# A change to a kernel

A Trainium2 kernel in Tile. Each change is traced through the code before it is run; then its result is given, and at the end why.

## The inputs

From the reference program:

~~~python
D_MODEL = 1024
BATCH = 1
SEQ = 256
DEPTH = 1
MIX_WIDTH = D_MODEL
MOBA_WIDTH = MIX_WIDTH // 2
MOBA_HEAD_DIM = 64
MOBA_HEADS = MOBA_WIDTH // MOBA_HEAD_DIM
MOBA_BLOCK = 256
MOBA_TOPK = 3
QUERY_CHUNK = 128
GDN_WIDTH = MIX_WIDTH - MOBA_WIDTH
GDN_HEAD_DIM = 128
GDN_HEADS = GDN_WIDTH // GDN_HEAD_DIM
GDN_CONV = 4
GDN_CHUNK = 64
IN_SPLITS = (MOBA_WIDTH,) * 4 + (GDN_WIDTH,) * 4 + (GDN_HEADS, GDN_HEADS)
IN_WIDTH = sum(IN_SPLITS)
RMS_EPS = 1e-6
NEG_INF = -1e30
kernel_name = "hymba_moba_gated_deltanet_sandwich"
_drawn_inputs = setup_inputs
def setup_inputs(seed: int = 0) -> dict:
    key = jax.random.key(seed)
    ks = jax.random.split(key, 9)
    f32 = jnp.float32
    x = jax.random.normal(ks[0], (BATCH, SEQ, D_MODEL), f32)
    norm_pre_w = 1.0 + 0.05 * jax.random.normal(ks[1], (DEPTH, D_MODEL), f32)
    w_in = jax.random.normal(ks[2], (DEPTH, D_MODEL, IN_WIDTH), f32) * D_MODEL ** -0.5
    conv_w = jax.random.normal(ks[3], (DEPTH, GDN_CONV, 3 * GDN_WIDTH), f32) * GDN_CONV ** -0.5
    a_log = jnp.log(jax.random.uniform(ks[4], (DEPTH, GDN_HEADS), f32, minval=1.0, maxval=16.0))
    dt = jnp.exp(jax.random.uniform(ks[5], (DEPTH, GDN_HEADS), f32,
                                    minval=math.log(1e-3), maxval=math.log(1e-1)))
    dt_bias = dt + jnp.log(-jnp.expm1(-dt))
    gdn_norm_w = 1.0 + 0.05 * jax.random.normal(ks[6], (DEPTH, GDN_HEAD_DIM), f32)
    w_out = jax.random.normal(ks[7], (DEPTH, MIX_WIDTH, D_MODEL), f32) * MIX_WIDTH ** -0.5
    norm_post_w = 1.0 + 0.05 * jax.random.normal(ks[8], (DEPTH, D_MODEL), f32)
    return {"x": x, "norm_pre_w": norm_pre_w, "w_in": w_in, "conv_w": conv_w,
            "a_log": a_log, "dt_bias": dt_bias, "gdn_norm_w": gdn_norm_w,
            "w_out": w_out, "norm_post_w": norm_post_w}
def setup_inputs(seed=0):
    import zlib
    import numpy as np
    out = dict(_drawn_inputs(seed))
    spreads = {}
    factors = {}
    for name, (base, spread) in spreads.items():
        noise = np.random.default_rng([zlib.crc32(name.encode()), seed]).standard_normal(out[name].shape)
        drawn = base * np.exp(spread * noise) if base else spread * noise
        out[name] = __import__('jax').numpy.asarray(drawn.astype(out[name].dtype))
    for name, factor in factors.items():
        out[name] = (out[name] * factor).astype(out[name].dtype)
    return out
~~~

## The kernel

This version passes the check below. Parts that the changes do not touch are left out, as marked.

~~~python
from contextlib import ExitStack
import concourse.bass as bass
import concourse.tile as tile
from concourse import mybir
from concourse._compat import with_exitstack
F32 = mybir.dt.float32
F32R = mybir.dt.float32r
BF16 = mybir.dt.bfloat16
I32 = mybir.dt.int32
AF = mybir.ActivationFunctionType
OP = mybir.AluOpType
AX = mybir.AxisListType
P = 128
T = 256
NT = T // P
D = 1024
KT = D // P
HA = 8
DA = 64
HG = 4
DG = 128
PIECE = 256
EPS = 1e-6
NEG = -1e30
BASE = 16
NB = P // BASE
RAW_BUFS = 4
HL_BUFS = 5
BANKS = 8
class Buf:
    def __init__(self, pool, tag, shape, dtype, name, prev):
        self.pool, self.tag, self.shape, self.dtype, self.name = pool, tag, list(shape), dtype, name
        self.prev, self.ap, self.touched, self.left, self.closed = prev, None, [], 0, False
    def view(self):
        return View(self, [(0, n) for n in self.shape], list(range(len(self.shape))), ())
class View:
    def __init__(self, buf, box, dims, steps):
        self.buf, self.box, self.dims, self.steps = buf, box, dims, steps
    def __getitem__(self, idx):
        idx = idx if isinstance(idx, tuple) else (idx,)
        box, dims = self.box, self.dims
        if dims is not None:
            if any(i is None for i in idx):
                dims = None
            else:
                box, dims = list(box), []
                for n, d in enumerate(self.dims):
                    lo, hi = box[d]
                    i = idx[n] if n < len(idx) else slice(None)
                    if isinstance(i, slice):
                        a, b, _ = i.indices(hi - lo)
                        box[d] = (lo + a, lo + b)
                        dims.append(d)
                    else:
                        box[d] = (lo + i, lo + i + 1)
        return View(self.buf, box, dims, self.steps + (lambda ap: ap[idx],))
    def rearrange(self, pattern, **kw):
        return View(self.buf, self.box, None, self.steps + (lambda ap: ap.rearrange(pattern, **kw),))
    def to_broadcast(self, shape):
        return View(self.buf, self.box, None, self.steps + (lambda ap: ap.to_broadcast(shape),))
    def bitcast(self, dtype):
        return View(self.buf, self.box, None, self.steps + (lambda ap: ap.bitcast(dtype),))
    def sized(self, n):
        v = View(self.buf, self.box, None, self.steps)
        v.n = n
        return v
    def size(self):
        n = getattr(self, "n", 1)
        if n > 1:
            return n
        for lo, hi in self.box[1:]:
            n *= hi - lo
        return n
    def resolve(self):
        ap = self.buf.ap
        for s in self.steps:
            ap = s(ap)
        return ap
def _overlap(a, b):
    return all(x[0] < y[1] and y[0] < x[1] for x, y in zip(a, b))
class Op:
    __slots__ = ("n", "eng", "call", "args", "kw", "cost", "table", "preds", "succs", "bufs", "start", "end", "pin", "late", "boost")
class Queue:
    def __init__(self, plan, eng, real):
        self._plan, self._eng, self._real = plan, eng, real
    def __getattr__(self, name):
        return lambda *a, **k: self._plan.record(self._eng, self._real, name, a, k)
class Plan:
    LAT = {
        "pe": {"pe": 0, "dve": 200, "act": 200, "pool": 250, "dma": 1250},
        "dve": {"pe": 165, "dve": 127, "act": 200, "pool": 160, "dma": 1250},
        "act": {"pe": 220, "dve": 145, "act": 150, "pool": 170, "dma": 1250},
        "pool": {"pe": 110, "dve": 70, "act": 110, "pool": 102, "dma": 1250},
        "dma": {"pe": 1200, "dve": 1000, "act": 1000, "pool": 1000, "dma": 0},
    }
    TABLE = {AF.Exp: "exp", AF.Silu: "silu", AF.Sqrt: "sqrt"}
    def __init__(self):
        self.ops, self.slots, self.counts, self.boost = [], {}, {}, 0
    def tile(self, pool, shape, dtype, name, tag=None, bufs=1):
        tag = tag or name
        n = self.counts.get(tag, 0)
        self.counts[tag] = n + 1
        slot = f"{tag}_{n % bufs}"
        buf = Buf(pool, slot, shape, dtype, name, self.slots.get(slot))
        self.slots[slot] = buf
        return buf.view()
    def bank(self, shape, name):
        return Buf(None, None, shape, F32, name, None).view()
    def record(self, eng, real, name, args, kw):
        op = Op()
        op.n, op.eng, op.args, op.kw = len(self.ops), eng, args, kw
        op.call = getattr(real, name)
        views = [a for a in list(args) + list(kw.values()) if isinstance(a, View)]
        outs = [a for a in (args[0] if args else None, kw.get("out"), kw.get("accum_out")) if isinstance(a, View)]
        op.pin, op.late, cost = kw.pop("pin", False), kw.pop("late", False), kw.pop("cost", None)
        op.boost = self.boost
        op.table = None
        if eng == "act":
            op.table = self.TABLE.get(args[2] if len(args) > 2 else None)
        if len(args) > 3 and args[3] == OP.pow:
            kw["pow"] = True
        op.cost = cost or self.cost(eng, name, views, kw)
        kw.pop("pow", None)
        op.preds, op.succs, op.bufs = {}, [], []
        whole = name == "matmul" and not (kw["start"] and kw["stop"])
        for v in views:
            w = any(v is o for o in outs)
            b = v.buf
            at = [(0, n) for n in b.shape] if w and whole else v.box
            assert not b.closed, b.name
            if w and b.prev is not None:
                for o, _, _ in b.prev.touched:
                    op.preds[o] = True
                b.prev.closed = True
            for o, box, ow in b.touched:
                if o is not op and (w or ow) and _overlap(box, at):
                    op.preds[o] = True
            b.touched.append((op, at, w))
            if b not in op.bufs:
                op.bufs.append(b)
        self.ops.append(op)
    @staticmethod
    def cost(eng, name, views, kw):
        if not views:
            return 1300
        n = max(v.size() for v in views if v.dims is not None or v is views[0] or hasattr(v, "n"))
        psum = any(v.buf.tag is None for v in views[1:])
        if eng == "pe":
            n = views[0].size()
            if name == "transpose":
                return max(25, 2.5 + n / 1.2)
            m, dt = views[1].size(), views[1].buf.dtype
            c = max(25 if dt == BF16 else 0.79 * m, 2.5 + n / 2.4)
            return 2 * c if dt == F32 else c
        if eng == "dve":
            if name == "tensor_reduce":
                n = max(v.size() for v in views)
            ap = 60 * (name == "tensor_scalar" and len(views) > 2 or name == "scalar_tensor_tensor" and n > 64)
            if name in ("tensor_copy", "tensor_scalar") and not psum:
                return 66 + ap + 0.53 * n
            return 66 + ap + 1.05 * n + (7 * n if name == "reciprocal" else 0)
        if eng == "act":
            return (51 if psum else 94) + 0.833 * n + 94 * sum(isinstance(kw.get(k), View) for k in ("scale", "bias", "accum_out"))
        if eng == "pool":
            if name == "tensor_tensor":
                return 300 + 165 * n if kw.get("pow") else 148 + (1.67 if len(views[0].buf.shape) == 4 else 2.1) * n
            return 30 + 0.85 * n if name == "memset" else 175 + 3.5 * n if n < 16 else 150 + 1.0 * n
        v = views[0]
        return max(60, (v.box[0][1] - v.box[0][0]) * v.size() * 4 / 360)
    def run(self, rank, banks, reverse=False):
        ops = self.ops
        left = {}
        for op in ops:
            left[op] = len(op.succs if reverse else op.preds)
            op.start = op.end = None
        for op in ops:
            for b in op.bufs:
                b.left = len({o for o, _, _ in b.touched})
                b.held = 0.0
        ready = {e: [] for e in ("pe", "dve", "act", "pool", "dma")}
        free = dict.fromkeys(ready, 700.0)
        free["dma"], free["pe"] = 1750.0, 1140.0
        at = {}
        def release(op):
            t = 0.0
            for p in op.succs if reverse else op.preds:
                a, b = (op, p) if reverse else (p, op)
                t = max(t, p.end + self.LAT[a.eng][b.eng])
            at[op] = t
            ready[op.eng].append(op)
        for op in ops:
            if not left[op]:
                release(op)
        bank_free = [0.0] * BANKS
        table = None
        for _ in range(len(ops)):
            best = None
            for e, todo in ready.items():
                cand = []
                for op in todo:
                    t = max(at[op], free[e])
                    if e != "pe":
                        t = max([t] + [b.held for b in op.bufs if b.tag is None])
                    need = [b for b in op.bufs if b.tag is None and b.ap is None] if banks else ()
                    if need:
                        if not bank_free:
                            continue
                        t = max(t, min(bank_free))
                    cand.append((t, op))
                if not cand:
                    continue
                t0 = min(c[0] for c in cand)
                t, op = min(
                    (c for c in cand if c[0] <= t0 + 1),
                    key=lambda c: (-1e9 if c[1].pin else 1e9 if c[1].late else rank[c[1]] - c[1].boost + (5000 if e == "act" and c[1].table not in (None, table) else 0), c[1].n),
                )
                if best is None or t < best[0]:
                    best = (t, op)
            t, op = best
            if banks:
                for b in op.bufs:
                    if b.tag is None and b.ap is None:
                        f = min(bank_free)
                        bank_free.remove(f)
                        b.ap = True
            op.start = t
            c = op.cost
            if op.eng == "pe" and t < COLD and not reverse:
                c *= 2
            if op.eng == "act" and op.table not in (None, table):
                table = op.table
                c += 1300
            op.end = t + c
            free[op.eng] = op.end
            ready[op.eng].remove(op)
            if op.eng != "pe":
                for b in op.bufs:
                    if b.tag is None:
                        b.held = op.end + 30
            if banks:
                for b in op.bufs:
                    b.left -= 1
                    if b.tag is None and not b.left:
                        bank_free.append(max(o.end for o, _, _ in b.touched) + 100)
            for s in op.preds if reverse else op.succs:
                left[s] -= 1
                if not left[s]:
                    release(s)
        for op in ops:
            for b in op.bufs:
                b.ap = None
        return max(op.end for op in ops)
    def order(self):
        for op in self.ops:
            for p in op.preds:
                p.succs.append(op)
        rank = {op: op.n for op in self.ops}
        best = None
        for _ in range(ROUNDS):
            span = self.run(rank, True)
            if best is None or span < best[0]:
                best = (span, {op: (not op.pin, op.start, op.n) for op in self.ops})
            back = self.run({op: -op.end for op in self.ops}, False, reverse=True)
            rank = {op: back - op.end for op in self.ops}
        self.span, self.best = best
        return sorted(self.ops, key=best[1].get)
    def emit(self, psum):
        todo = self.order()
        for op in self.ops:
            for b in op.bufs:
                b.left = len({o for o, _, _ in b.touched})
        open_banks = list(range(BANKS))
        for op in todo:
            for b in op.bufs:
                if b.ap is None:
                    if b.tag is None:
                        b.closed = open_banks.pop(0)
                        full = psum.tile([P, 512], F32, tag=f"bank{b.closed}", name=b.name)
                        n = 1
                        for s in b.shape[1:]:
                            n *= s
                        ap = full[:, :n]
                        if len(b.shape) == 3:
                            ap = ap.rearrange("p (a b) -> p a b", a=b.shape[1])
                        b.ap = ap
                    else:
                        b.ap = b.pool.tile(b.shape, b.dtype, tag=b.tag, name=b.name)
            args = [a.resolve() if isinstance(a, View) else a for a in op.args]
            kw = {k: a.resolve() if isinstance(a, View) else a for k, a in op.kw.items()}
            op.call(*args, **kw)
            for b in op.bufs:
                b.left -= 1
                if b.tag is None and not b.left:
                    open_banks.append(b.closed)
ROUNDS = 4
XSQ = -4000
WARM = 22
COLD = 6900
@with_exitstack
def tile_hybrid(
    ctx: ExitStack,
    tc: tile.TileContext,
    x: bass.AP,
    norm_pre_w: bass.AP,
    w_in: bass.AP,
    conv_w: bass.AP,
    a_log: bass.AP,
    dt_bias: bass.AP,
    gdn_norm_w: bass.AP,
    w_out: bass.AP,
    norm_post_w: bass.AP,
    out: bass.AP,
):
    nc = tc.nc
    ctx.enter_context(tc.manual_schedule())
    sb = ctx.enter_context(tc.tile_pool(name="sb", bufs=1))
    psum = ctx.enter_context(tc.tile_pool(name="ps", bufs=1, space=bass.MemoryType.PSUM))
    plan = Plan()
    V, A, PE, G = (Queue(plan, e, r) for e, r in
                   (("dve", nc.vector), ("act", nc.scalar), ("pe", nc.tensor), ("pool", nc.gpsimd)))
    SP, AQ = Queue(plan, "dma", nc.sync), Queue(plan, "dma", nc.scalar)
    def const(shape, name, dtype=F32):
        return plan.tile(sb, shape, dtype, name)
    def tmp(tag, shape, name, dtype=F32, bufs=2):
        return plan.tile(sb, shape, dtype, name, tag=tag, bufs=bufs)
    def sl(tag, shape, name, dtype=F32):
        return plan.tile(sb, shape, dtype, name, tag=tag)
    bank = plan.bank
    w_cols = w_in[0].rearrange("(kt p) n -> p kt n", p=P)
    A.preload_act_table_set("exp_and_others", pin=True)
    svp = const([KT, P], "svp")
    sv = const([49, P], "sv")
# ... lines 333 to 335 left out
    av_raw = plan.tile(sb, [P, KT, PIECE], F32, "raw_av0", tag="raw", bufs=RAW_BUFS)
    for half in range(2):
        for t in range(NT):
            cs = slice(half * D // 2, (half + 1) * D // 2)
            SP.dma_start(xs[t][:, cs], x[0, t * P : (t + 1) * P, cs], pin=True)
        if half == 0:
            SP.dma_start(svp, norm_pre_w[0].rearrange("(c p) -> c p", p=P), pin=True)
        for k in range(0, KT // 4 if half == 0 else KT, 2):
            if half == 0 or k:
                SP.dma_start(av_raw[:, k : k + 2, :], w_cols[:, k : k + 2, 1024 : 1024 + PIECE], pin=True)
    SP.dma_start(sv[0:48, :], conv_w[0].rearrange("j (c p) -> (j c) p", p=P), pin=True)
    SP.dma_start(sv[48:49, :], gdn_norm_w, pin=True)
    SP.dma_start(alog, a_log[0].partition_broadcast(P), pin=True)
    SP.dma_start(dtb, dt_bias[0].partition_broadcast(P), pin=True)
    def load_piece(c0, name, parts=1):
        raw = plan.tile(sb, [P, KT, PIECE], F32, name, tag="raw", bufs=RAW_BUFS)
        n = KT // parts
        for i in range(parts):
            SP.dma_start(raw[:, i * n : (i + 1) * n, :], w_cols[:, i * n : (i + 1) * n, c0 : c0 + PIECE])
        return raw
    wz = const([P, 512], "wz", BF16)
    V.memset(wz, 0.0, pin=True)
    pz = bank([P, 512], "ps_warm")
    for i in range(WARM):
        PE.matmul(pz[:, :256], wz[:, :P], wz[:, :256], start=True, stop=True, late=True)
    ident = const([P, P], "ident")
    G.memset(ident, 1.0)
    G.affine_select(out=ident, in_=ident, pattern=[[1, P]], compare_op=OP.is_equal,
                    fill=0.0, base=0, channel_multiplier=-1)
    identb = const([P, P], "identb", BF16)
    V.tensor_copy(identb, ident)
    ones = const([P, P], "ones")
    G.memset(ones, 1.0)
    onesr = const([P, P], "onesr", F32R)
    V.tensor_copy(onesr, ones)
    triu = const([P, P], "triu")
    G.affine_select(out=triu, in_=ones, pattern=[[1, P]], compare_op=OP.is_ge,
                    fill=0.0, base=0, channel_multiplier=-1)
    cmask = const([P, P], "cmask", BF16)
    G.memset(cmask, 0.0)
    G.affine_select(out=cmask, in_=cmask, pattern=[[1, P]], compare_op=OP.is_ge,
                    fill=NEG, base=0, channel_multiplier=-1)
    blk = const([P, NB, BASE], "blk")
    G.memset(blk, 1.0)
    G.affine_select(out=blk, in_=blk, pattern=[[-BASE, NB], [0, BASE]], compare_op=OP.is_ge,
                    fill=0.0, base=0, channel_multiplier=1)
    G.affine_select(out=blk, in_=blk, pattern=[[BASE, NB], [0, BASE]], compare_op=OP.is_ge,
                    fill=0.0, base=BASE - 1, channel_multiplier=-1)
    blkr = const([P, P], "blkr", F32R)
    V.tensor_copy(blkr, blk.rearrange("p b c -> p (b c)"))
    blks = const([P, NB, BASE], "blks")
    G.affine_select(out=blks, in_=blk, pattern=[[BASE, NB], [1, BASE]], compare_op=OP.is_gt,
                    fill=0.0, base=0, channel_multiplier=-1)
    emod = const([P, BASE], "emod")
    V.tensor_reduce(emod, ident.rearrange("p (b k) -> p k b", k=BASE), op=OP.add, axis=AX.X)
    nl = P // (2 * BASE)
    lvl = const([P, nl, 2, BASE], "lvl")
    G.memset(lvl[:, :, 0, :], 0.0)
    G.memset(lvl[:, :, 1, :], 1.0)
    G.affine_select(out=lvl[:, :, 1, :], in_=lvl[:, :, 1, :], pattern=[[-2 * BASE, nl], [0, BASE]],
                    compare_op=OP.is_ge, fill=0.0, base=0, channel_multiplier=1)
    G.affine_select(out=lvl[:, :, 1, :], in_=lvl[:, :, 1, :], pattern=[[2 * BASE, nl], [0, BASE]],
                    compare_op=OP.is_ge, fill=0.0, base=BASE - 1, channel_multiplier=-1)
    bias0 = const([P, P + T], "bias0")
    G.iota(bias0[:, :P], pattern=[[1, P]], base=0, channel_multiplier=-1,
           allow_small_or_imprecise_dtypes=True)
    G.affine_select(out=bias0[:, :P], in_=bias0[:, :P], pattern=[[-1, P]], compare_op=OP.is_ge,
                    fill=NEG, base=0, channel_multiplier=1)
    G.iota(bias0[:, P:], pattern=[[1, T]], base=-P, channel_multiplier=-1,
           allow_small_or_imprecise_dtypes=True)
    G.affine_select(out=bias0[:, P:], in_=bias0[:, P:], pattern=[[-1, T]], compare_op=OP.is_ge,
                    fill=NEG, base=P, channel_multiplier=1)
    slopes = [2.0 ** -(h + 1) for h in range(HA)]
    qscale = const([P, HA // 2], "qscale")
# ... lines 410 to 416 left out
    def raise_to(y, x, e, shape):
        n = 1
        for d in shape[1:]:
            n *= d
        ev = power[e][:, :n]
        if len(shape) == 3:
            ev = ev.rearrange("p (a b) -> p a b", a=shape[1])
        G.tensor_tensor(y, x, ev, OP.pow)
    def columns(rows, n, name):
        ps = bank([P, n], f"ps_{name}")
        PE.transpose(ps, rows, ident[:n, :n])
        c = const([P, n], name)
        V.tensor_copy(c, ps)
        return c
# ... lines 431 to 443 left out
    plan.boost = XSQ
# ... lines 445 to 450 left out
    plan.boost = 0
# ... lines 452 to 462 left out
    rb2 = rb[:, None, :].to_broadcast([P, 2, T])
    def split_into(raw_ap, hi_ap, lo_ap, eng=V):
        A.activation(hi_ap, raw_ap, AF.Copy)
        eng.tensor_tensor(lo_ap, raw_ap, hi_ap, OP.subtract)
    def hl_tiles(shape, name):
        return [plan.tile(sb, shape, F32R, f"{name}_{p}", tag=p, bufs=HL_BUFS) for p in ("hi", "lo")]
    def proj_piece(c0, name):
        raw = load_piece(c0, f"raw_{name}")
        ps = bank([P, 2, T], f"ps_{name}")
        for c in range(2):
            hi, lo = hl_tiles([P, KT, P], f"{name}{c}")
            split_into(raw[:, :, c * P : (c + 1) * P], hi, lo)
            for k in range(KT):
                PE.matmul(ps[:, c, :], hi[:, k, :], hhi[:, k, :], start=(k == 0), stop=False)
                PE.matmul(ps[:, c, :], hi[:, k, :], hlo[:, k, :], start=False, stop=False)
                PE.matmul(ps[:, c, :], lo[:, k, :], hhi[:, k, :], start=False, stop=(k == KT - 1))
        return ps
    va = const([P, NT, HA * DA], "va")
    ba = const([P, NT, 2 * HG], "ba")
    for hh in range(2):
        n = PIECE + 2 * HG * hh
        raw = av_raw
        if hh:
            raw = plan.tile(sb, [P, KT, n], F32, f"raw_av{hh}", tag="raw", bufs=RAW_BUFS)
# ... lines 487 to 490 left out
        banks = [bank([P, n], f"ps_av{hh}_{t}") for t in range(NT)]
# ... lines 492 to 508 left out
    plan.boost = 30000
    GS = [P, NT, HG]
    def gt(name):
        return const(GS, name)
    bet = gt("bet")
    A.activation(bet, ba[:, :, :HG], AF.Exp, scale=-1.0)
    V.tensor_scalar(bet, bet, 1.0, None, op0=OP.add)
    V.reciprocal(bet, bet)
    ea = const([P, HG], "ea")
    A.activation(ea, alog, AF.Exp)
    xa = gt("xa")
    V.tensor_tensor(xa, ba[:, :, HG:], dtb[:, None, :].to_broadcast(GS), OP.add)
    ab = gt("ab")
    A.activation(ab, xa, AF.Abs)
    A.activation(ab, ab, AF.Exp, scale=-1.0)
    s2 = gt("s2")
    V.tensor_scalar(s2, ab, 2.0, None, op0=OP.add)
    V.reciprocal(s2, s2)
    V.tensor_tensor(s2, s2, ab, OP.mult)
# ... lines 528 to 531 left out
    for n in (15, 13, 11, 9, 7, 5, 3):
        V.scalar_tensor_tensor(acc, acc, 2.0 / n, z2, op0=OP.add, op1=OP.mult)
    V.scalar_tensor_tensor(acc, acc, 2.0, s2, op0=OP.add, op1=OP.mult)
    V.scalar_tensor_tensor(acc, xa, 0.0, acc, op0=OP.max, op1=OP.add)
    gneg = gt("gneg")
    V.tensor_tensor(gneg, acc, ea[:, None, :].to_broadcast(GS), OP.mult)
    gg = [const(GS, f"gg{i}", F32R) for i in range(2)]
    V.tensor_scalar(gg[0], gneg, -1.0, None, op0=OP.mult)
    V.scalar_tensor_tensor(gg[1], gneg, -1.0, gg[0], op0=OP.mult, op1=OP.subtract)
    HB = [P, HG, P]
    ngc = gt("ngc")
    egc = gt("egc")
    dT = []
    for t in range(NT):
        pc = bank([P, HG], f"ps_gc{t}")
        PE.matmul(pc, triu, gneg[:, t, :], start=True, stop=True)
        V.tensor_copy(ngc[:, t, :], pc)
        A.activation(egc[:, t, :], ngc[:, t, :], AF.Exp, scale=-1.0)
        pr = bank(HB, f"ps_gr{t}")
        d = sl(f"dT{t}", HB, f"dT{t}")
        PE.matmul(pr, identb, cmask[:, None, :].to_broadcast(HB), start=True, stop=False)
        for i in range(2):
            gu = sl(f"gu{i}", HB, f"gu{t}{i}", F32R)
            G.tensor_tensor(gu, triu[:, None, :].to_broadcast(HB), gg[i][:, t, :, None].to_broadcast(HB), OP.mult, cost=1003)
            PE.matmul(pr, onesr, gu, start=False, stop=(i == 1))
        for h in range(HG):
            A.activation(d[:, h, :], pr[:, h, :], AF.Exp, bias=ngc[:, t, h : h + 1])
        dT.append(d)
    plan.boost = 0
    def conv_proj(group, dst, name):
        for half in range(2):
            ps = proj_piece(2048 + group * 512 + half * PIECE, f"{name}{half}")
            xr = tmp("convx", [P, 2, T], f"x_{name}{half}")
            V.tensor_tensor(xr, ps, rb2, OP.mult)
            y = tmp("convy", [P, 2, T], f"y_{name}{half}")
            for c in range(2):
                ct = group * 4 + half * 2 + c
                A.activation(y[:, c, :], xr[:, c, :], AF.Copy, scale=cols[:, 36 + ct : 37 + ct])
                for j in (2, 1, 0):
                    sft = 3 - j
                    V.scalar_tensor_tensor(y[:, c, sft:], xr[:, c, : T - sft],
                                           cols[:, j * 12 + ct : j * 12 + ct + 1], y[:, c, sft:],
                                           op0=OP.mult, op1=OP.add)
            A.activation(dst[:, half * 2 : half * 2 + 2, :], y, AF.Silu)
    def token_major(src, t, name):
        ps = bank(HB, f"ps_{name}{t}")
        for h in range(HG):
            PE.transpose(ps[:, h, :], src[:, h, t * P : (t + 1) * P], ident)
        return ps
    def sumsq(src, name):
        m = gt(f"m_{name}")
        pss = []
        for t in range(NT):
            ps = token_major(src, t, f"t{name}")
            pss.append(ps)
            for h in range(HG):
                jk = tmp("sqj", [P, P], f"sq_{name}{t}{h}")
                A.activation(jk, ps[:, h, :], AF.Square, accum_out=m[:, t, h : h + 1])
        V.tensor_scalar(m, m, EPS, None, op0=OP.add)
        return m, pss
    kT = sl("s0", [P, HG, T], "kT")
# ... lines 593 to 602 left out
    for t in range(NT):
        ts = slice(t * P, (t + 1) * P)
        pk = bank(HB, f"ps_kk{t}")
        b = sl(f"bT{t}", HB, f"bT{t}")
        for h in range(HG):
            PE.matmul(pk[:, h, :], kT[:, h, ts], kT[:, h, ts], start=True, stop=True)
        for h in range(HG):
            V.scalar_tensor_tensor(b[:, h, :], pk[:, h, :], dd[:, t, h : h + 1], dT[t][:, h, :],
                                   op0=OP.mult, op1=OP.mult)
        bT.append(b)
    kdec = sl("kdec", HB, "kdec")
    V.tensor_tensor(kdec, ktok[0], dT[0][:, :, P - 1 : P].to_broadcast(HB), OP.mult)
    NH = NT * HG
    CB = [P, HG, NB, BASE]
    cmp_ = const([P, NH, BASE], "cmp")
    ghi = const([P, NH, BASE], "ghi", F32R)
    glo = const([P, NH, BASE], "glo", F32R)
    wc = const([P, NH, BASE], "wc")
    gb = []
    for t in range(NT):
        hs = slice(t * HG, (t + 1) * HG)
        eb = emod[:, None, :].to_broadcast([P, HG, BASE])
        ms = sl(f"ms{t}", CB, f"msk{t}")
        G.tensor_tensor(ms, bT[t].rearrange("p h (b c) -> p h b c", b=NB), blks[:, None].to_broadcast(CB), OP.mult, cost=1225)
        V.tensor_reduce(cmp_[:, hs, :], ms.rearrange("p h b c -> p h c b"), op=OP.add, axis=AX.X)
        V.scalar_tensor_tensor(cmp_[:, hs, :], cmp_[:, hs, :], -1.0, eb, op0=OP.mult, op1=OP.add)
        V.tensor_copy(ghi[:, hs, :], cmp_[:, hs, :])
        V.tensor_tensor(glo[:, hs, :], cmp_[:, hs, :], ghi[:, hs, :], OP.subtract)
        g_ = sl(f"gb{t}", [P, HG, BASE, BASE], f"gb{t}")
        RS = [P, HG, BASE, BASE]
        parts = []
        for tag, part in (("s3", ghi), ("s4", glo)):
            r = sl(tag, RS, f"gR{tag}{t}", F32R)
            G.tensor_tensor(r, part[:, hs, None, :].to_broadcast(RS), emod[:, None, :, None].to_broadcast(RS), OP.mult)
            parts.append(r)
        for u in range(2):
            us = slice(2 * u, 2 * u + 2)
            pg = bank([P, 512], f"ps_gb{t}{u}")
            for i, r in enumerate(parts):
                PE.matmul(pg, blkr, r[:, us, :, :].rearrange("p h k c -> p (h k c)"), start=(i == 0), stop=(i == 1))
            A.activation(g_[:, us, :, :].rearrange("p h k c -> p (h k c)"), pg, AF.Copy)
        gb.append(g_)
        V.tensor_copy(wc[:, hs, :], eb)
    for c in range(1, BASE):
        for t in range(NT):
            hs = slice(t * HG, (t + 1) * HG)
            pr_ = tmp(f"wprod{t}", [P, HG, BASE], f"wprod{c}_{t}")
            V.tensor_tensor(pr_[:, :, : c + 1], wc[:, hs, : c + 1], gb[t][:, :, : c + 1, c], OP.mult)
            V.tensor_reduce(wc[:, hs, c : c + 1], pr_[:, :, : c + 1], op=OP.add, axis=AX.X)
    wT, xX = [], []
    for t in range(NT):
        w = sl(f"wT{t}", HB, f"wT{t}")
        V.tensor_tensor(w.rearrange("p h (b c) -> p h b c", b=NB),
                        wc[:, t * HG : (t + 1) * HG, None, :].to_broadcast(CB),
                        blk[:, None].to_broadcast(CB), OP.mult)
        xt = sl(f"xX{t}", HB, f"xX{t}")
        V.transpose(xt.rearrange("p h c -> p (h c)"), w.rearrange("p h c -> p (h c)"))
        wT.append(w)
        xX.append(xt)
    n = P // (2 * BASE)
    def half_cols(m, i, h=None):
        if h is None:
            return m.rearrange("p h (n two s) -> p h n two s", n=n, two=2)[:, :, :, i, :]
        return m[:, h, :].rearrange("p (n two s) -> p n two s", n=n, two=2)[:, :, i, :]
    for t in range(NT):
        ns = sl(f"ms{t}", HB, f"ns{t}")
        G.tensor_tensor(ns, bT[t], lvl.rearrange("p n two s -> p (n two s)")[:, None, :].to_broadcast(HB), OP.mult)
        yz = sl(f"yz{t}", HB, f"yz{t}")
        G.memset(yz, 0.0)
        py = bank([P, HG, 64], f"ps_y16_{t}")
        for h in range(HG):
            PE.matmul(py[:, h, :], ns[:, h, :], half_cols(xX[t], 0, h), start=True, stop=True)
        A.activation(half_cols(yz, 0).sized(256), py.rearrange("p h (n s) -> p h n s", n=n), AF.Copy)
        pw = bank([P, HG, 64], f"ps_w16_{t}")
        for h in range(HG):
# ... lines 678 to 681 left out
        for m, i, p_ in ((wT[t], 1, pw), (xX[t], 0, px)):
            hc = half_cols(m, i).sized(256)
            V.tensor_tensor(hc, hc, p_.rearrange("p h (n s) -> p h n s", n=n), OP.subtract)
    L = 2 * BASE
    for t in range(NT):
        py = bank([P, HG, L], f"ps_y32_{t}")
        pw = bank([P, HG, L], f"ps_w32_{t}")
        px = bank([P, HG, L], f"ps_x32_{t}")
        yz = sl(f"yz{t}", [P, HG, L], f"yz32_{t}")
        halves = [(slice(b, b + L), slice(b + L, b + 2 * L)) for b in range(0, P, 2 * L)]
        for r1, r2 in halves:
            for h in range(HG):
# ... lines 694 to 703 left out
    H = P // 2
    for t in range(NT):
        py = bank([P, HG, H], f"ps_y64_{t}")
# ... lines 707 to 715 left out
    mq, _ = sumsq(qT, "q")
# ... lines 717 to 735 left out
    S = None
    for t in range(NT):
# ... lines 738 to 757 left out
        if t == 0:
# ... lines 759 to 761 left out
            S = sl("S", HB, "S")
# ... lines 763 to 780 left out
        G.tensor_scalar(m, m, EPS, None, op0=OP.add)
# ... lines 782 to 791 left out
    QT = ((0, slice(0, P)), (1, slice(P, P + T)))
# ... lines 793 to 834 left out
    def mix_split(mm, hi, lo, half):
        hs = slice(2 * half, 2 * half + 2)
        A.activation(hi[:, hs, :], mm, AF.Copy)
        V.tensor_tensor(lo[:, hs, :], mm, hi[:, hs, :], OP.subtract)
    def z_piece(c0, name):
        ps = proj_piece(c0, name)
        z = tmp("convx", [P, 2, T], f"x_{name}")
        V.tensor_tensor(z, ps, rb2, OP.mult)
        A.activation(z, z, AF.Silu)
        return z
# ... lines 845 to 865 left out
    for part, (k0, hi_m, lo_m) in enumerate(((4, dhi, dlo), (0, ahi, alo))):
        pieces = []
        for n in range(2):
            raw = plan.tile(sb, [P, 4, 512], F32, f"raw_o{part}{n}", tag="raw", bufs=RAW_BUFS)
# ... lines 870 to 906 left out
_INS = ["x", "norm_pre_w", "w_in", "conv_w", "a_log", "dt_bias", "gdn_norm_w", "w_out", "norm_post_w"]
_OUTS = [((1, 256, 1024), "float32")]
def kernel(**inputs):
# ... lines 910 to 915 left out
    arrays, args = {}, []
    for name in _INS:
        a = _np.ascontiguousarray(inputs[name])
        arrays[f"in_{name}_dram"] = a
        args.append(nc.dram_tensor(f"in_{name}_dram", a.shape, _mybir.dt.from_np(a.dtype), kind="ExternalInput").ap())
    for i, (shape, dtype) in enumerate(_OUTS):
        dt = _mybir.dt.from_np(_np.dtype(dtype))
        args.append(nc.dram_tensor(f"out_{i}_dram", shape, dt, kind="ExternalOutput").ap())
# ... lines 924 to 928 left out
~~~

## The check

Each version is built for the chip and then run in the instruction-level simulator with its race detector on. The run must end, and the outputs must be finite and agree with the reference within bounds. A version can fail by a data race, a semaphore race, a deadlock, NaN or inf, wrong values, a read of memory that it has not written, or a refusal by the build. The simulator fills memory that was never written with NaN and refuses most reads of bytes that still belong to an earlier tile. Tile gives a tile its slot at its first write; tiles of one tag take their slots in the order in which the code first writes them, while other ready work may be reordered; a deadlock over slots is found when the kernel is built.

## Change 1, to the kernel above

~~~diff
--- before.py
+++ after.py
@@ -1,3 +1,4 @@
+import math
 from contextlib import ExitStack
 import concourse.bass as bass
 import concourse.tile as tile
@@ -79,7 +80,7 @@
 def _overlap(a, b):
     return all(x[0] < y[1] and y[0] < x[1] for x, y in zip(a, b))
 class Op:
-    __slots__ = ("n", "eng", "call", "args", "kw", "cost", "table", "preds", "succs", "bufs", "start", "end", "pin", "late", "boost")
+    __slots__ = ("n", "eng", "call", "args", "kw", "cost", "table", "preds", "succs", "bufs", "start", "end", "pin", "late", "boost", "work")
 class Queue:
     def __init__(self, plan, eng, real):
         self._plan, self._eng, self._real = plan, eng, real
@@ -91,7 +92,7 @@
         "dve": {"pe": 165, "dve": 127, "act": 200, "pool": 160, "dma": 1250},
         "act": {"pe": 220, "dve": 145, "act": 150, "pool": 170, "dma": 1250},
         "pool": {"pe": 110, "dve": 70, "act": 110, "pool": 102, "dma": 1250},
-        "dma": {"pe": 1200, "dve": 1000, "act": 1000, "pool": 1000, "dma": 0},
+        "dma": {"pe": 1200, "dve": 1000, "act": 1000, "pool": 1000, "dma": 2200},
     }
     TABLE = {AF.Exp: "exp", AF.Silu: "silu", AF.Sqrt: "sqrt"}
     def __init__(self):
@@ -121,6 +122,10 @@
             kw["pow"] = True
         op.cost = cost or self.cost(eng, name, views, kw)
         kw.pop("pow", None)
+        op.work = 0.0
+        if eng == "pe":
+            k, m = views[1].box[0][1] - views[1].box[0][0], P if name == "transpose" else views[1].size()
+            op.work = max(k, m) / P * views[0].size() / (1.2 if views[1].buf.dtype == F32 else 2.4)
         op.preds, op.succs, op.bufs = {}, [], []
         whole = name == "matmul" and not (kw["start"] and kw["stop"])
         for v in views:
@@ -191,8 +196,8 @@
         for op in ops:
             if not left[op]:
                 release(op)
-        bank_free = [0.0] * BANKS
-        table = None
+        bank_free = [(0.0, i) for i in range(BANKS)]
+        table, load = None, 1.0
         for _ in range(len(ops)):
             best = None
             for e, todo in ready.items():
@@ -205,28 +210,33 @@
                     if need:
                         if not bank_free:
                             continue
-                        t = max(t, min(bank_free))
+                        t = max(t, min(bank_free)[0])
                     cand.append((t, op))
                 if not cand:
                     continue
                 t0 = min(c[0] for c in cand)
                 t, op = min(
                     (c for c in cand if c[0] <= t0 + 1),
-                    key=lambda c: (-1e9 if c[1].pin else 1e9 if c[1].late else rank[c[1]] - c[1].boost + (5000 if e == "act" and c[1].table not in (None, table) else 0), c[1].n),
+                    key=lambda c: (-1e9 if c[1].pin else 1e9 if c[1].late else rank[c[1]] - c[1].boost
+                    + (TABLE if e == "act" and c[1].table not in (None, table) else 0)
+                    + (SPARSE if load < LOAD and e == "pe" and c[1].work < 0.75 * c[1].cost else 0), c[1].n),
                 )
-                if best is None or t < best[0]:
-                    best = (t, op)
-            t, op = best
+                if best is None or (t, rank[op]) < best[0]:
+                    best = ((t, rank[op]), op, t)
+            _, op, t = best
             if banks:
                 for b in op.bufs:
                     if b.tag is None and b.ap is None:
                         f = min(bank_free)
                         bank_free.remove(f)
-                        b.ap = True
+                        b.ap, b.closed = True, f[1]
             op.start = t
             c = op.cost
             if op.eng == "pe" and t < COLD and not reverse:
                 c *= 2
+            if op.eng == "pe":
+                f = math.exp(-(t + c - free["pe"]) / WINDOW)
+                load = load * f + (1 - f) * op.work / (t + c - free["pe"])
             if op.eng == "act" and op.table not in (None, table):
                 table = op.table
                 c += 1300
@@ -241,7 +251,7 @@
                 for b in op.bufs:
                     b.left -= 1
                     if b.tag is None and not b.left:
-                        bank_free.append(max(o.end for o, _, _ in b.touched) + 100)
+                        bank_free.append((max(o.end for o, _, _ in b.touched) + 200, b.closed))
             for s in op.preds if reverse else op.succs:
                 left[s] -= 1
                 if not left[s]:
@@ -259,23 +269,19 @@
         for _ in range(ROUNDS):
             span = self.run(rank, True)
             if best is None or span < best[0]:
-                best = (span, {op: (not op.pin, op.start, op.n) for op in self.ops})
+                best = (span, {op: (not op.pin, op.start, op.n) for op in self.ops},
+                        {b: b.closed for op in self.ops for b in op.bufs if b.tag is None})
             back = self.run({op: -op.end for op in self.ops}, False, reverse=True)
             rank = {op: back - op.end for op in self.ops}
-        self.span, self.best = best
+        self.span, self.best, self.banks = best
         return sorted(self.ops, key=best[1].get)
     def emit(self, psum):
         todo = self.order()
-        for op in self.ops:
-            for b in op.bufs:
-                b.left = len({o for o, _, _ in b.touched})
-        open_banks = list(range(BANKS))
         for op in todo:
             for b in op.bufs:
                 if b.ap is None:
                     if b.tag is None:
-                        b.closed = open_banks.pop(0)
-                        full = psum.tile([P, 512], F32, tag=f"bank{b.closed}", name=b.name)
+                        full = psum.tile([P, 512], F32, tag=f"bank{self.banks[b]}", name=b.name)
                         n = 1
                         for s in b.shape[1:]:
                             n *= s
@@ -288,13 +294,13 @@
             args = [a.resolve() if isinstance(a, View) else a for a in op.args]
             kw = {k: a.resolve() if isinstance(a, View) else a for k, a in op.kw.items()}
             op.call(*args, **kw)
-            for b in op.bufs:
-                b.left -= 1
-                if b.tag is None and not b.left:
-                    open_banks.append(b.closed)
 ROUNDS = 4
+TABLE = 5000
+WINDOW = 1500.0
+LOAD = 0.6
+SPARSE = 100000
 XSQ = -4000
-WARM = 22
+WARM = 18
 COLD = 6900
 @with_exitstack
 def tile_hybrid(
@@ -314,6 +320,7 @@
     nc = tc.nc
     ctx.enter_context(tc.manual_schedule())
     sb = ctx.enter_context(tc.tile_pool(name="sb", bufs=1))
+    dram = ctx.enter_context(tc.tile_pool(name="dram", bufs=1, space=bass.MemoryType.DRAM))
     psum = ctx.enter_context(tc.tile_pool(name="ps", bufs=1, space=bass.MemoryType.PSUM))
     plan = Plan()
     V, A, PE, G = (Queue(plan, e, r) for e, r in
@@ -362,8 +369,6 @@
     G.memset(ident, 1.0)
     G.affine_select(out=ident, in_=ident, pattern=[[1, P]], compare_op=OP.is_equal,
                     fill=0.0, base=0, channel_multiplier=-1)
-    identb = const([P, P], "identb", BF16)
-    V.tensor_copy(identb, ident)
     ones = const([P, P], "ones")
     G.memset(ones, 1.0)
     onesr = const([P, P], "onesr", F32R)
@@ -371,18 +376,12 @@
     triu = const([P, P], "triu")
     G.affine_select(out=triu, in_=ones, pattern=[[1, P]], compare_op=OP.is_ge,
                     fill=0.0, base=0, channel_multiplier=-1)
-    cmask = const([P, P], "cmask", BF16)
-    G.memset(cmask, 0.0)
-    G.affine_select(out=cmask, in_=cmask, pattern=[[1, P]], compare_op=OP.is_ge,
-                    fill=NEG, base=0, channel_multiplier=-1)
     blk = const([P, NB, BASE], "blk")
     G.memset(blk, 1.0)
     G.affine_select(out=blk, in_=blk, pattern=[[-BASE, NB], [0, BASE]], compare_op=OP.is_ge,
                     fill=0.0, base=0, channel_multiplier=1)
     G.affine_select(out=blk, in_=blk, pattern=[[BASE, NB], [0, BASE]], compare_op=OP.is_ge,
                     fill=0.0, base=BASE - 1, channel_multiplier=-1)
-    blkr = const([P, P], "blkr", F32R)
-    V.tensor_copy(blkr, blk.rearrange("p b c -> p (b c)"))
     blks = const([P, NB, BASE], "blks")
     G.affine_select(out=blks, in_=blk, pattern=[[BASE, NB], [1, BASE]], compare_op=OP.is_gt,
                     fill=0.0, base=0, channel_multiplier=-1)
@@ -549,13 +548,15 @@
         A.activation(egc[:, t, :], ngc[:, t, :], AF.Exp, scale=-1.0)
         pr = bank(HB, f"ps_gr{t}")
         d = sl(f"dT{t}", HB, f"dT{t}")
-        PE.matmul(pr, identb, cmask[:, None, :].to_broadcast(HB), start=True, stop=False)
         for i in range(2):
             gu = sl(f"gu{i}", HB, f"gu{t}{i}", F32R)
             G.tensor_tensor(gu, triu[:, None, :].to_broadcast(HB), gg[i][:, t, :, None].to_broadcast(HB), OP.mult, cost=1003)
-            PE.matmul(pr, onesr, gu, start=False, stop=(i == 1))
-        for h in range(HG):
-            A.activation(d[:, h, :], pr[:, h, :], AF.Exp, bias=ngc[:, t, h : h + 1])
+            PE.matmul(pr, onesr, gu, start=(i == 0), stop=(i == 1))
+        for h in range(HG):
+            V.tensor_scalar(d[:, h, :], pr[:, h, :], ngc[:, t, h : h + 1], 0.0, op0=OP.add, op1=OP.min)
+        A.activation(d, d, AF.Exp)
+        G.affine_select(out=d, in_=d, pattern=[[0, HG], [1, P]], compare_op=OP.is_ge,
+                        fill=0.0, base=0, channel_multiplier=-1)
         dT.append(d)
     plan.boost = 0
     def conv_proj(group, dst, name):
@@ -615,8 +616,6 @@
     NH = NT * HG
     CB = [P, HG, NB, BASE]
     cmp_ = const([P, NH, BASE], "cmp")
-    ghi = const([P, NH, BASE], "ghi", F32R)
-    glo = const([P, NH, BASE], "glo", F32R)
     wc = const([P, NH, BASE], "wc")
     gb = []
     for t in range(NT):
@@ -626,28 +625,17 @@
         G.tensor_tensor(ms, bT[t].rearrange("p h (b c) -> p h b c", b=NB), blks[:, None].to_broadcast(CB), OP.mult, cost=1225)
         V.tensor_reduce(cmp_[:, hs, :], ms.rearrange("p h b c -> p h c b"), op=OP.add, axis=AX.X)
         V.scalar_tensor_tensor(cmp_[:, hs, :], cmp_[:, hs, :], -1.0, eb, op0=OP.mult, op1=OP.add)
-        V.tensor_copy(ghi[:, hs, :], cmp_[:, hs, :])
-        V.tensor_tensor(glo[:, hs, :], cmp_[:, hs, :], ghi[:, hs, :], OP.subtract)
-        g_ = sl(f"gb{t}", [P, HG, BASE, BASE], f"gb{t}")
-        RS = [P, HG, BASE, BASE]
-        parts = []
-        for tag, part in (("s3", ghi), ("s4", glo)):
-            r = sl(tag, RS, f"gR{tag}{t}", F32R)
-            G.tensor_tensor(r, part[:, hs, None, :].to_broadcast(RS), emod[:, None, :, None].to_broadcast(RS), OP.mult)
-            parts.append(r)
-        for u in range(2):
-            us = slice(2 * u, 2 * u + 2)
-            pg = bank([P, 512], f"ps_gb{t}{u}")
-            for i, r in enumerate(parts):
-                PE.matmul(pg, blkr, r[:, us, :, :].rearrange("p h k c -> p (h k c)"), start=(i == 0), stop=(i == 1))
-            A.activation(g_[:, us, :, :].rearrange("p h k c -> p (h k c)"), pg, AF.Copy)
+        dr = plan.tile(dram, [P, HG * BASE], F32, f"rows{t}")
+        SP.dma_start(dr, cmp_[:, hs, :])
+        g_ = sl(f"gb{t}", [P, BASE, HG, BASE], f"gb{t}")
+        SP.dma_start(g_, dr.rearrange("(b k) f -> b (k f)", k=BASE)[:, None, :].to_broadcast([NB, BASE, BASE * HG * BASE]))
         gb.append(g_)
         V.tensor_copy(wc[:, hs, :], eb)
     for c in range(1, BASE):
         for t in range(NT):
             hs = slice(t * HG, (t + 1) * HG)
             pr_ = tmp(f"wprod{t}", [P, HG, BASE], f"wprod{c}_{t}")
-            V.tensor_tensor(pr_[:, :, : c + 1], wc[:, hs, : c + 1], gb[t][:, :, : c + 1, c], OP.mult)
+            V.tensor_tensor(pr_[:, :, : c + 1], wc[:, hs, : c + 1], gb[t][:, : c + 1, :, c].rearrange("p k h -> p h k"), OP.mult)
             V.tensor_reduce(wc[:, hs, c : c + 1], pr_[:, :, : c + 1], op=OP.add, axis=AX.X)
     wT, xX = [], []
     for t in range(NT):
~~~

### Trace

1. The hunks, in order.
- `import math`; `work` is added to `Op.__slots__`; LAT dma to dma goes from 0 to 2200.
- `record` computes `op.work` for PE ops.
- `run`: `bank_free` becomes (time, index) pairs. `load`, `TABLE` and `SPARSE` enter the key, the tie-break uses rank, and `b.closed` holds the bank index. The release margin goes from 100 to 200.
- `order` saves `self.banks`; `emit` uses it in place of `open_banks`.
- Constants: `WARM` 18 and four new names. A DRAM pool `dram` is added.
- `identb`, `cmask` and `blkr` are removed.
- The decay matrix `d`: mask matmul removed; add/min on DVE, one Exp, one `affine_select` on Pool.
- `ghi`, `glo`, the `s3`/`s4` parts, `ps_gb` banks and their matmuls are removed. `rows{t}` in DRAM and two SP DMAs replace them; `gb{t}` changes from [P,h,k,c] to [P,k,h,c].
- The read of `gb[t]` follows the new layout.

2. New names in the planner. Inside `run`, does `TABLE` mean the dict `self.TABLE`? A method body does not see class scope, so it resolves to the module's `TABLE = 5000`. `WINDOW`, `LOAD` and `SPARSE` are module names defined before `kernel` runs. `op.work` is set to 0.0 for every op and then for PE from `views[1]`. For `PE.matmul(pz[:, :256], wz[:, :P], ...)`, k=128, m=128, n=256, giving 106.7. For `PE.transpose(ps, rows, ...)`, m is set to P. Every box has a dimension 0.

3. Can `op.work / (t + c - free["pe"])` divide by zero? t is at least `free["pe"]` and c is at least 25 times 0.79 or 2.5, so the divisor is positive. `free` is updated only later, at `free[op.eng] = op.end`. `best` is a triple ((t, rank), op, t), and `_, op, t = best` matches it.

4. Bank assignment. Trip one: `bank_free` is (0.0,0)..(0.0,7); the first op that needs a bank takes index 0, with `b.ap, b.closed = True, 0`. The second buffer takes index 1. When the last toucher of a buffer on bank 0 ends at E, (E+200, 0) is appended. A later taker has `t = max(t, min(bank_free)[0])`, so its start is at least E+200. Emission sorts by `op.start`, so every access of the old buffer, all with starts below E, precedes the first access of the new one. The 1 ns freedom in `c[0] <= t0 + 1` cannot bridge 200 ns.

5. Could the saved map belong to another round than the saved order? Both are built in the same `best = (...)` tuple, before the reverse run, and the reverse run passes `banks=False`, which never writes `b.closed`. `assert not b.closed` lies in `record`, which is over by then. `b.ap` is reset to None at the end of `run`, so `emit` makes each tile. Every bank buffer touched is a key. The map is consistent, and two live buffers never share a tag.

6. Could the sparse penalty reorder dependent ops? Only ready ops are candidates, and release requires `p.end + LAT`. The emitted order stays topological, so queue waits cannot form a cycle in it. Could all engines be left without a candidate, because eight banks are held by buffers whose next op needs a ninth? Then `best` stays None and unpacking raises. That greedy hazard existed before; the new ranking changes its path. Four `ps_gb` banks are removed, which lowers pressure. Parts of the bank users are left out (lines 678 to 715, 738 to 834), so the remaining risk cannot be computed.

7. `d`. `PE.matmul(pr, onesr, gu, start=(i == 0), stop=(i == 1))`: trip 0 clears the written bits and overwrites, trip 1 adds. Both operands are F32R. The shape [128,4,128] is 512 fp32, one bank. pr[p,h,f] is the sum over k≤f of g, or G[f]; `ngc[p]` is -G[p]. The DVE gives min(G[f]-G[p], 0).

8. Does the min damage kept entries? g is -softplus times exp(a_log), never positive, so for f≥p the difference is at most 0 apart from rounding. For f<p it is positive and clamps to 0, so Exp gives 1, never inf. Then `affine_select` with pattern [[0,HG],[1,P]], multiplier -1, keeps f-p≥0: at p=0 all 128, at p=64 f from 64, at p=127 only f=127. The rest becomes 0.0, which is what NEG gave through Exp. The diagonal keeps 1. The mask equals the old one.

9. Legality here: the DVE reads one PSUM tensor plus an SBUF pointer scalar and writes fp32 SBUF; Pool touches only `d` in SBUF. `A.activation(d, d, AF.Exp)` passes one View object twice; both count as writes, and the predecessors are the four slice writes. All 512 columns of `d` are written before it. In `record`, `args[3] == OP.pow` compares 0.0 and is false. Readers `dT[t][:, h, :]` and `dT[0][:, :, P-1:P]` overlap the select's box, so they are ordered after it.

10. The DRAM bounce. `SP.dma_start(dr, cmp_[:, hs, :])` writes [128,64] from [128,4,16]: 64 elements per partition in both, f = h*16+c. The box of `dr` is (0,128),(0,64); the second DMA's view, after rearrange, keeps that box, so `_overlap` adds the edge. Does plan order suffice? By the Trainium skill's DMA page, two DMAs on one queue are not ordered, and the dependent one must wait for the full completion semaphore. `dr` is a tile of a pool, so Tile tracks its RAW and puts in that wait. `rows0` and `rows1` have separate tags, so there is no reuse.

11. Contents of `g_`. The source `dr.rearrange("(b k) f -> b (k f)", k=BASE)` is [8,1024]; with the inserted dim, broadcast [8,16,1024]. Flattened: outer (b,j)=16b+j, inner k*64+h*16+c. The destination [128,16,4,16] has the same 131072 elements in the order p,k,h,c. Partition 37 (b=2, j=5) gets rows 32..47. The old matmul gave block row 16b+k, column c, for each h; identical, now with the axes k and h swapped.

12. Shapes differ by rank between the two sides: [128,4,16] against [128,64], and [128,16,4,16] against [8,16,1024]. Does the builder accept this? Element counts and order agree. The Trainium skill's DMA page warns of an SBUF-side pattern whose later dim steps partitions; here the SBUF destination keeps its 128 partitions as dim 0, and the repeat is on the DRAM source, which may repeat. Each destination element is named once. Whether rank mismatch is refused is not shown in the printed lines.

13. The reader: `gb[t][:, : c + 1, :, c].rearrange("p k h -> p h k")` is [P,4,c+1], matching `wc[:, hs, : c + 1]`. Trip c=1 uses rows k=0,1 at column 1; c=8 uses k=0..8; c=15 uses k=0..15 at column 15. `cmp_` is not written again for the same `hs`: t=0 uses 0:4, t=1 uses 4:8. `wc` is computed as before, now from unsplit fp32.

14. Removed names. `identb`, `cmask` and `blkr` had their printed uses removed with them. `ghi`, `glo` and `parts` likewise. Uses in left-out lines cannot be seen. Slots `s3`/`s4` lose their `gR` buffers: a later buffer's `prev` then links to the earlier buffer of its slot, if there is one, so closing still follows real writes. SBUF only shrinks.

15. Weighing. No data fault follows from the printed code. The remaining risks are a refusal over DMA shapes, a hidden use of a removed constant, and bank starvation in the planner, all at build. The riskiest new access is the broadcast read of `rows{t}`, closed by the overlap of the two `dr` boxes and Tile's wait on the first DMA. The forecast is a pass.

Verdict before the run: it passes the check (chance of passing: 84 in 100).

### Result

The version passed the check.

## Why change 1 passed

A near version produced NaN or inf:

~~~text
NonfiniteError: dt.float32@ps_gr0_580_set+384:[[512, 128], [1, 128]]_acted has 80 nonfinite elements, 0.48828125%
~~~

From that version to this one (the hunks that bear on the fault; 7 others are left out):

~~~diff
--- before.py
+++ after.py
@@ -555,5 +554,6 @@
             PE.matmul(pr, onesr, gu, start=(i == 0), stop=(i == 1))
         for h in range(HG):
-            A.activation(d[:, h, :], pr[:, h, :], AF.Exp, bias=ngc[:, t, h : h + 1])
+            V.tensor_scalar(d[:, h, :], pr[:, h, :], ngc[:, t, h : h + 1], 0.0, op0=OP.add, op1=OP.min)
+        A.activation(d, d, AF.Exp)
         G.affine_select(out=d, in_=d, pattern=[[0, HG], [1, P]], compare_op=OP.is_ge,
                         fill=0.0, base=0, channel_multiplier=-1)
~~~

The rule, from the code, is that the exponent must be bounded before `Exp`. Once the `cmask` matmul is gone, `pr` plus `ngc` for f<p is G[f]-G[p], a sum of positive decay terms that can exceed what fp32 exp holds. The later `affine_select` sets those entries to 0.0, but only after `Exp` has run. In the passing version `V.tensor_scalar(..., op0=OP.add, op1=OP.min)` with 0.0 caps them, so `A.activation(d, d, AF.Exp)` yields at most 1. Entries with f>=p are at most 0 apart from rounding, so the cap leaves them in place. The kernel before the change was protected by `cmask`, which added NEG to `pr` before `Exp`.

The near version ran `A.activation(d[:, h, :], pr[:, h, :], AF.Exp, bias=ngc[...])` with no cap. Its message names `ps_gr0` at offset 384 with shape 128 by 128, which is t=0, h=3 (3 × 128), after the activation. It counts 80 nonfinite elements, and 80/16384 is 0.48828125%. Inf from overflow in the unmasked f<p half is the likely form, since the message says only nonfinite. The error is raised at the activation, before the select could overwrite those elements.

On a chip. No chip run of this version is shown, and a pass in the simulator leaves that open.

The trace in hindsight. Step 8 decided it: the clamp makes `Exp` "gives 1, never inf", and the near run confirms that the place was real.

Step 3 is false where it says "c is at least 25 times 0.79 or 2.5". The 25 and `0.79 * m` are alternatives inside `max`, the 25 holding for BF16 weights and transposes. The bound that always holds is a cost above 2.5, so the divisor is still positive.

The pass settles for the builder and simulator the doubts of steps 6, 12 and 14: bank starvation, DMA operands of unequal rank, and hidden uses of removed constants. Steps 6 and 14 rested on left-out lines; step 12 left builder behaviour open.

To carry over. When an additive mask before `Exp` becomes a select after it, check the largest exponent in the discarded entries and find the line that caps it before the activation.
